# A change to a kernel

A Trainium2 kernel in Tile for eight cores. Each change is traced through the code before it is run; then its result is given, and at the end why.

## The inputs

From the reference program:

~~~python
D_MODEL = 1024
BATCH = 1
SEQ = 1024
DEPTH = 1
CHUNK = 64
N_META = 16
EPS = 1e-6
POOL_GROUPS = 4
POOL_WINDOWS = (2, 4, 8, 16)
POOL_WIDTH = D_MODEL // 4
POOL_GDIM = POOL_WIDTH // POOL_GROUPS
CONV_WIDTH = D_MODEL // 4
CONV_KSIZE = 31
FOX_HEADS = 8
FOX_HEAD_DIM = 64
FOX_WIDTH = FOX_HEADS * FOX_HEAD_DIM
Q_BLOCK = 128
N_BRANCH = 3
IN_SPLITS = (POOL_WIDTH, CONV_WIDTH, CONV_WIDTH, FOX_WIDTH, FOX_WIDTH, FOX_WIDTH, FOX_HEADS, N_BRANCH * D_MODEL)
N_IN = sum(IN_SPLITS)
N_GROUPS = 4
EXPERTS_PER_GROUP = 4
N_EXPERTS = N_GROUPS * EXPERTS_PER_GROUP
TOP_K = 2
EXPERT_HIDDEN = D_MODEL // 4
kernel_name = "hybrid_pool_conv_fox_hmoe_meta"
_drawn_inputs = setup_float32
def setup_float32(seed: int = 0) -> dict:
    key = jax.random.key(0)
    ks = jax.random.split(key, 32)
    f32 = jnp.float32
    nrm = lambda k, shape, s: (jax.random.normal(k, shape, f32) * s).astype(f32)
    D = D_MODEL
    return {
        "x": nrm(ks[0], (BATCH, SEQ, D), 1.0),
        "meta": nrm(ks[1], (N_META, D), 1.0),
        "norm1_g": 1.0 + nrm(ks[2], (DEPTH, D), 0.02),
        "w_in": nrm(ks[3], (DEPTH, D, N_IN), D ** -0.5),
        "b_forget": jax.random.uniform(ks[4], (DEPTH, FOX_HEADS), f32, 1.0, 6.0),
        "pool_w": nrm(ks[5], (DEPTH, POOL_GROUPS, POOL_GDIM, POOL_GDIM), POOL_GDIM ** -0.5),
        "pool_b": nrm(ks[6], (DEPTH, POOL_GROUPS, POOL_GDIM), 0.01),
        "pool_scale": 1.0 + nrm(ks[7], (DEPTH, POOL_WIDTH), 0.1),
        "conv_w": nrm(ks[8], (DEPTH, CONV_KSIZE, CONV_WIDTH), CONV_KSIZE ** -0.5),
        "conv_b": nrm(ks[9], (DEPTH, CONV_WIDTH), 0.01),
        "conv_ln_g": 1.0 + nrm(ks[10], (DEPTH, CONV_WIDTH), 0.02),
        "conv_ln_b": nrm(ks[11], (DEPTH, CONV_WIDTH), 0.01),
        "w_out_a": nrm(ks[12], (DEPTH, POOL_WIDTH, D), POOL_WIDTH ** -0.5),
        "w_out_b": nrm(ks[13], (DEPTH, CONV_WIDTH, D), CONV_WIDTH ** -0.5),
        "w_out_c": nrm(ks[14], (DEPTH, FOX_WIDTH, D), FOX_WIDTH ** -0.5),
        "w_o": nrm(ks[15], (DEPTH, D, D), D ** -0.5),
        "norm2_g": 1.0 + nrm(ks[16], (DEPTH, D), 0.02),
        "router_g": nrm(ks[17], (DEPTH, D, N_GROUPS), D ** -0.5),
        "router_g_b": nrm(ks[18], (DEPTH, N_GROUPS), 0.01),
        "router_e": nrm(ks[19], (DEPTH, D, N_EXPERTS), D ** -0.5),
        "router_e_b": nrm(ks[20], (DEPTH, N_EXPERTS), 0.01),
        "exp_w1": nrm(ks[21], (DEPTH, N_EXPERTS, D, EXPERT_HIDDEN), D ** -0.5),
        "exp_w3": nrm(ks[22], (DEPTH, N_EXPERTS, D, EXPERT_HIDDEN), D ** -0.5),
        "exp_w2": nrm(ks[23], (DEPTH, N_EXPERTS, EXPERT_HIDDEN, D), EXPERT_HIDDEN ** -0.5),
        "final_g": 1.0 + nrm(ks[24], (D,), 0.02),
    }
def setup_float32(seed=0):
    import zlib
    import numpy as np
    out = dict(_drawn_inputs(seed))
    spreads = {}
    factors = {'norm1_g': 2.754,
     'pool_b': 23.799,
     'conv_b': 5.543,
     'conv_ln_g': 16.46,
     'conv_ln_b': 32.451,
     'router_g_b': 20.557,
     'router_e_b': 43.311,
     'final_g': 8.083,
     'norm2_g': 6.217}
    for name, (base, spread) in spreads.items():
        noise = np.random.default_rng([zlib.crc32(name.encode()), seed]).standard_normal(out[name].shape)
        drawn = base * np.exp(spread * noise) if base else spread * noise
        out[name] = __import__('jax').numpy.asarray(drawn.astype(out[name].dtype))
    for name, factor in factors.items():
        out[name] = (out[name] * factor).astype(out[name].dtype)
    return out
def setup_inputs():
    return {k: jnp.asarray(v).astype(jnp.bfloat16) for k, v in setup_float32(0).items()}
~~~

## The kernel

This version passes the check below.

~~~python
import numpy as np
import concourse.bass as bass
import concourse.tile as tile
from concourse import mybir
F32 = mybir.dt.float32
BF = mybir.dt.bfloat16
HF = mybir.dt.float16
ALU = mybir.AluOpType
ACT = mybir.ActivationFunctionType
AX = mybir.AxisListType
GROUPS = [list(range(8))]
EPS = 1e-6
CAP = 64
LIM = CAP
NEG = -1e30
def input_shard_spec():
    return {}
def kernel(tc, ins, outs):
    nc = tc.nc
    out = outs[0]
    from contextlib import ExitStack
    with ExitStack() as es:
        P = es.enter_context(tc.sbuf_pool(name="sb", bufs=1))
        PR = es.enter_context(tc.sbuf_pool(name="rot", bufs=2))
        psA = es.enter_context(tc.psum_pool(name="psA", bufs=2))
        psB = es.enter_context(tc.psum_pool(name="psB", bufs=2))
        psC = es.enter_context(tc.psum_pool(name="psC", bufs=2))
        def T(shape, dt, name, tag=None):
            return P.tile(shape, dt, name=name, tag=tag or name)
        def A2(dt=F32):
            n = 1024 if dt == F32 else 2048
            return psA.tile([128, n], dt, name="pa", tag="pa")
        def B1(dt=F32):
            n = 512 if dt == F32 else 1024
            return psB.tile([128, n], dt, name="pb", tag="pb")
        def C1(dt=F32):
            n = 512 if dt == F32 else 1024
            return psC.tile([128, n], dt, name="pc", tag="pc")
        mm = nc.tensor.matmul
        V, S, G = nc.vector, nc.scalar, nc.gpsimd
        pid = nc.sync.partition_id()
        x = ins["x"]
        w_in = ins["w_in"]
        id_f = T([128, 128], F32, "id_f")
        id_b = T([128, 128], BF, "id_b")
        id_h = T([128, 128], HF, "id_h")
        tri = T([128, 128], F32, "tri")
        stri = T([128, 128], BF, "stri")
        cmask = T([128, 128], BF, "cmask")
        cmaskT = T([128, 128], BF, "cmaskT")
        ones_f = T([128, 128], F32, "ones_f")
        iota = T([128, CAP], F32, "iota")
        mhalf = T([128, 9], F32, "mhalf")
        V.memset(ones_f[:], 1.0)
        V.memset(cmask[:], 0.0)
        V.memset(cmaskT[:], 0.0)
        V.memset(mhalf[:], -0.5)
        ebase = T([128, 9], F32, "ebase")
        V.memset(ebase[:], float(np.e))
        lnw = T([128, 1], F32, "lnw")
        S.activation(lnw[:], ones_f[:, 0:1], ACT.Ln)
        G.affine_select(out=id_f[:], in_=ones_f[:], pattern=[[-1, 128]], compare_op=ALU.is_equal, fill=0.0, base=0, channel_multiplier=1)
        V.tensor_copy(id_b[:], id_f[:])
        V.tensor_copy(id_h[:], id_f[:])
        SYNC = mybir.DependencyInfo(mybir.DependencyClass.Sync, mybir.DependencyReason.DATA)
        chain = []
        def load(dst, src, depth=2):
            d = nc.sync.dma_start(out=dst, in_=src)
            if len(chain) >= depth:
                tc.add_manual_dep(d.ins, chain[-depth].ins.name, SYNC, reason="paced loads")
            chain.append(d)
            return d
        x_all = T([128, 8, 1024], BF, "x_all", "w_o")
        x_own = T([128, 1024], BF, "x_own")
        x_hal = T([32, 1024], BF, "x_hal")
        x_meta = T([16, 1024], BF, "x_meta")
        hm_src = T([32, 1024], BF, "hm_src")
        hmask = T([32, 2], F32, "hmask")
        stage1 = T([8, 128], BF, "stage1")
        stage = T([128, 128], BF, "stage")
        V.memset(hm_src[:], 0.0)
        m_np = np.zeros((8, 32, 2), np.float32)
        m_np[1:, :, 0] = 1.0
        m_np[0, :, 1] = 1.0
        m_dr = nc.inline_tensor(m_np, name="halo_mask_tab")
        wi = w_in[0].rearrange("(k p) n -> p k n", p=128)
        xv = x[0].rearrange("(s p) f -> p s f", p=128)
        w_own = T([128, 8, 194], BF, "w_own")
        bfo = T([128, 1], BF, "bfo")
        w_ab = T([128, 8, 768], BF, "w_ab")
        w_g = [T([128, 8, 1024], BF, "w_g%d" % i) for i in range(3)]
        S.dma_start(out=stage1[:], in_=ins["norm1_g"][0].rearrange("(c p) -> c p", p=128))
        S.dma_start(out=x_meta[:], in_=ins["meta"][:, :])
        for q in range(3):
            nc.sync.dma_start(out=w_own[:, :, q * 64:(q + 1) * 64], in_=wi[:, :, bass.ds(pid * 64 + 768 + q * 512, 64)])
        with nc.allow_non_contiguous_dma(reason="one forget column"):
            nc.sync.dma_start(out=w_own[:, :, 192:193], in_=wi[:, :, bass.ds(pid + 2304, 1)])
        for q in range(4):
            if q == 2:
                nc.sync.dma_start(out=x_own[:], in_=x[0, bass.ds(pid * 128, 128), :])
                nc.sync.dma_start(out=x_hal[:], in_=x[0, bass.ds((pid * 128 + 992) % 1024, 32), :])
                nc.sync.dma_start(out=hm_src[16:32, :], in_=ins["meta"][:, :])
                nc.sync.dma_start(out=hmask[:], in_=m_dr[bass.ds(pid, 1), :, :].rearrange("a p f -> (a p) f"))
            load(x_all[:, 2 * q:2 * q + 2, :], xv[:, 2 * q:2 * q + 2, :], 9)
        nc.sync.dma_start(out=bfo[:], in_=ins["b_forget"][0, bass.ds(pid, 1)].partition_broadcast(128))
        rb_g = T([128, 20], BF, "rb")
        g2bc = T([128, 1024], BF, "g2bc", "x_meta")
        w_r = T([128, 8, 20], BF, "w_r")
        pw = T([128, 2, 128], BF, "pw")
        V.memset(pw[:], 0.0)
        V.memset(stage[:], 0.0)
        for c in range(2):
            load(w_ab[:, :, c * 384:(c + 1) * 384], wi[:, :, c * 384:(c + 1) * 384])
        wos = T([128, 1024], BF, "wos")
        nc.sync.dma_start(out=wos[:], in_=ins["w_o"][0, bass.ds(pid * 128, 128), :])
        load(w_r[:, :, 0:4], ins["router_g"][0].rearrange("(k p) n -> p k n", p=128))
        load(w_r[:, :, 4:20], ins["router_e"][0].rearrange("(k p) n -> p k n", p=128))
        for g6 in range(6):
            load(w_g[g6 // 2][:, :, (g6 % 2) * 512:(g6 % 2 + 1) * 512], wi[:, :, 2312 + g6 * 512:2312 + (g6 + 1) * 512])
        w_oab = T([128, 2, 2, 1024], BF, "w_oab")
        w_oa, w_ob = w_oab[:, 0], w_oab[:, 1]
        w_oc = T([128, 4, 1024], BF, "w_oc")
        w_o = T([128, 8, 1024], BF, "w_o")
        load(w_oa, ins["w_out_a"][0].rearrange("(k p) n -> p k n", p=128))
        load(w_ob, ins["w_out_b"][0].rearrange("(k p) n -> p k n", p=128))
        load(w_oc[:], ins["w_out_c"][0].rearrange("(k p) n -> p k n", p=128))
        wov = ins["w_o"][0].rearrange("(k p) n -> p k n", p=128)
        load(w_o[:, 0:4], wov[:, 0:4])
        load(w_o[:, 4:8], wov[:, 4:8])
        load(g2bc[:], ins["norm2_g"][0].partition_broadcast(128))
        e13 = T([128, 2, 2, 8, 256], BF, "e13", "w_g0")
        e1, e3 = e13[:, 0], e13[:, 1]
        e2 = T([128, 2, 2, 1024], BF, "e2", "w_oab")
        for e in range(2):
            load(e1[:, e], ins["exp_w1"][0, bass.ds(pid + 8 * e, 1)].rearrange("a (k p) n -> p (a k) n", p=128))
            load(e3[:, e], ins["exp_w3"][0, bass.ds(pid + 8 * e, 1)].rearrange("a (k p) n -> p (a k) n", p=128))
        for e in range(2):
            load(e2[:, e], ins["exp_w2"][0, bass.ds(pid + 8 * e, 1)].rearrange("a (k p) n -> p (a k) n", p=128))
        fgbc = T([128, 1024], BF, "fgbc", "wos")
        load(fgbc[:], ins["final_g"][:].partition_broadcast(128))
        G.affine_select(out=tri[:], in_=ones_f[:], pattern=[[1, 128]], compare_op=ALU.is_ge, fill=0.0, base=0, channel_multiplier=-1)
        G.affine_select(out=cmask[:], in_=cmask[:], pattern=[[-1, 128]], compare_op=ALU.is_ge, fill=NEG, base=0, channel_multiplier=1)
        G.affine_select(out=cmaskT[:], in_=cmaskT[:], pattern=[[1, 128]], compare_op=ALU.is_ge, fill=NEG, base=0, channel_multiplier=-1)
        G.iota(iota[:], pattern=[[1, CAP]], base=1000, channel_multiplier=0, allow_small_or_imprecise_dtypes=True)
        V.tensor_tensor(out=stri[:], in0=tri[:], in1=id_f[:], op=ALU.subtract)
        pwarm = A2()
        for i in range(6):
            mm(pwarm[:, 0:128], id_f[:], id_f[:], start=True, stop=True, skip_group_check=True)
        def warm(n):
            for _ in range(n):
                mm(pwarm[:, 512:1024], id_b[:], id_b[:].unsqueeze(1).to_broadcast([128, 4, 128]), start=True, stop=True, skip_group_check=True)
        def rsqrt(dst, src, n, scale, w=1):
            t = P.tile([128, w], F32, name="rs_t%d" % rsqrt.k)
            rsqrt.k += 1
            V.tensor_scalar(out=t[0:n], in0=src, scalar1=scale, scalar2=EPS, op0=ALU.mult, op1=ALU.add)
            G.tensor_tensor(out=dst, in0=t[0:n], in1=mhalf[0:n, 0:w], op=ALU.pow)
        rsqrt.k = 0
        vecT = T([128, 128], F32, "vecT")
        pv = B1(BF)
        nc.tensor.transpose(pv[:, 0:8], stage1[:], id_b[0:8, 0:8])
        g1T = T([128, 8], F32, "g1T")
        V.tensor_copy(g1T[:], pv[:, 0:8])
        def vec(nme, i):
            if nme == "norm1_g":
                return g1T[:, i:i + 1]
            k = rows[nme] + i
            return vecT[:, k:k + 1]
        wq = T([128, 8, 194], HF, "wq")
        wl = T([128, 8, 128], HF, "wl")
        wt32 = T([128, 8, 193], F32, "wt32", "t1")
        g1b = g1T[:].unsqueeze(2)
        xT = T([128, 8, 1040], BF, "xT")
        junk = T([128, 1024], BF, "junk")
        junk2 = T([128, 1024], BF, "junk2")
        ss = T([128, 12], F32, "ss")
        V.memset(ss[:, 8:9], 1.0)
        rstd_a = T([128, 9], F32, "rstd_a")
        qT = T([97, 1024], HF, "qT")
        kT = T([97, 1040], HF, "kT")
        V.memset(qT[64:96, :], 8.0)
        V.memset(kT[64:96, :], 0.0)
        V.memset(kT[96:97, :], 8.0)
        vt = T([128, 9, 66], HF, "vt")
        V.memset(vt[:, :, 64:66], 1.0)
        rep = T([128, 1040], F32, "rep")
        z = T([128, 9], F32, "z")
        za = T([128, 9], F32, "za")
        zm = T([128, 9], F32, "zm")
        zt = T([128, 9, 2], F32, "zt")
        V.memset(zt[:], 0.0)
        lf = T([128, 9], F32, "lf")
        def xpose(s):
            px = C1(BF) if s % 2 else B1(BF)
            pxv = px[:].rearrange("p (k t) -> p k t", k=8)
            for k in range(8):
                nc.tensor.transpose(pxv[:, k, :], x_all[:, s, k * 128:(k + 1) * 128], id_b[:])
            V.tensor_copy(xT[:, :, s * 128:(s + 1) * 128], pxv)
        def square(s, e):
            if e is S:
                S.activation(junk[:], x_all[:, s, :], ACT.Square, accum_out=ss[:, s:s + 1])
            else:
                e.scalar_tensor_tensor(out=junk2[:], in0=x_all[:, s, :], scalar=1.0, in1=x_all[:, s, :], op0=ALU.mult, op1=ALU.mult,
                                       accum_out=ss[:, s:s + 1])
        pqks = {}
        reps = {}
        def qk_mm(h, c0, c1, i_):
            n = c1 - c0
            if i_ == 0:
                pqks[h] = A2()
            for k in range(8):
                mm(pqks[h][:, 0:n], (wq, wl)[i_][:, k, 0:128], xT[:, k, c0:c1], start=(i_ == 0 and k == 0), stop=(i_ == 1 and k == 7))
        def rep_mm(h, c0, c1):
            prep_ = C1()
            for s in range(c0 // 128, (c1 + 127) // 128):
                n = min(128, c1 - s * 128)
                mm(prep_[:, s * 128 - c0:s * 128 - c0 + n], rstd_a[0:n, s:s + 1].to_broadcast([n, 128]), id_f[0:n, 0:n], start=True, stop=True,
                   skip_group_check=True)
            S.copy(rep[:, c0:c1], prep_[:, 0:c1 - c0])
        def qk_out(h, c0, c1):
            n = c1 - c0
            V.tensor_tensor(out=kT[0:64, c0:c1], in0=pqks[h][64:128, 0:n], in1=rep[64:128, c0:c1], op=ALU.mult)
            if h < 2:
                V.tensor_tensor(out=qT[0:64, c0:c1], in0=pqks[h][0:64, 0:n], in1=rep[0:64, c0:c1], op=ALU.mult)
        pvs = {}
        def vproj(t0, t1_):
            pvs[t0] = B1()
            for s in range(t0, t1_):
                n = 128 if s < 8 else 16
                for k in range(8):
                    mm(pvs[t0][0:n, (s - t0) * 66:(s - t0) * 66 + 66], xT[:, k, s * 128:s * 128 + n], wq[:, k, 128:194], start=(k == 0), stop=(k == 7),
                       skip_group_check=True)
        def vout(t0, t1_):
            pv3 = pvs[t0][:, 0:330].rearrange("p (a b) -> p a b", a=5)
            parts = [(128, t0, min(t1_, 8))] + ([(16, 8, 9)] if t1_ == 9 else [])
            for n, a_, b_ in parts:
                rb_ = rstd_a[0:n, a_:b_].unsqueeze(2)
                V.tensor_tensor(out=zt[0:n, a_:b_, :], in0=pv3[0:n, a_ - t0:b_ - t0, 64:66], in1=rb_.to_broadcast([n, b_ - a_, 2]), op=ALU.mult)
            c = slice(t0, t1_)
            V.scalar_tensor_tensor(out=z[:, c], in0=zt[:, c, 0], scalar=bfo[:], in1=zt[:, c, 1], op0=ALU.add, op1=ALU.add)
            V.tensor_scalar(out=zm[:, c], in0=z[:, c], scalar1=0.0, scalar2=None, op0=ALU.min)
            V.scalar_tensor_tensor(out=za[:, c], in0=zm[:, c], scalar=2.0, in1=z[:, c], op0=ALU.mult, op1=ALU.subtract)
            vout.last = G.tensor_tensor(out=za[:, c], in0=ebase[:, c], in1=za[:, c], op=ALU.pow)
            S.activation(za[:, c], za[:, c], ACT.Ln, bias=1.0)
            for n, a_, b_ in parts:
                rb_ = rstd_a[0:n, a_:b_].unsqueeze(2)
                V.tensor_tensor(out=vt[0:n, a_:b_, 0:64], in0=pv3[0:n, a_ - t0:b_ - t0, 0:64], in1=rb_.to_broadcast([n, b_ - a_, 64]), op=ALU.mult)
            V.tensor_tensor(out=lf[:, c], in0=zm[:, c], in1=za[:, c], op=ALU.subtract)
        uh = T([128, 8, 160], HF, "uh")
        ul = T([128, 8, 160], HF, "ul")
        rstd = T([128, 1], F32, "rstd")
        rstd_h = T([32, 1], F32, "rstd_h")
        scn = T([128, 8], F32, "scn")
        F9 = T([128, 9], F32, "F9")
        F27 = T([128, 9, 2], HF, "F27")
        ET = mybir.EngineType
        tmp_h = T([128, 8, 160], F32, "tmp_h", "th")
        hal, hal2 = x_hal, hm_src
        xTo = T([128, 8, 128], BF, "xTo")
        with tc.manual_schedule(engines={ET.PE, ET.Activation, ET.DVE, ET.Pool}):
            V.tensor_tensor(out=wt32[:], in0=w_own[:, :, 0:193], in1=g1b.to_broadcast([128, 8, 193]), op=ALU.mult)
            S.copy(wq[:, :, 0:193], wt32[:])
            warm(10)
            xpose(0)
            xpose(1)
            square(0, S)
            square(1, S)
            V.tensor_tensor(out=wq[:, :, 193:194], in0=wt32[:, :, 192:193], in1=wq[:, :, 192:193], op=ALU.subtract)
            G.tensor_tensor(out=wl[:], in0=wt32[:, :, 0:128], in1=wq[:, :, 0:128], op=ALU.subtract)
            warm(2)
            xpose(2)
            xpose(3)
            square(2, S)
            square(3, V)
            pxo = C1(BF)
            for k in range(8):
                nc.tensor.transpose(pxo[:, k * 128:(k + 1) * 128], x_own[:, k * 128:(k + 1) * 128], id_b[:])
            V.tensor_tensor(out=tmp_h[:, :, 32:160], in0=pxo[:].rearrange("p (k t) -> p k t", k=8), in1=g1b.to_broadcast([128, 8, 128]), op=ALU.mult)
            V.tensor_copy(xTo[:], pxo[:].rearrange("p (k t) -> p k t", k=8))
            qk_mm(0, 0, 512, 0)
            rsqrt(rstd_a[:, 0:4], ss[:, 0:4], 128, 1.0 / 1024, 4)
            xpose(4)
            xpose(5)
            square(4, S)
            square(5, S)
            rep_mm(0, 0, 512)
            xpose(6)
            xpose(7)
            px2 = C1(BF)
            px2v = px2[:, 0:128].rearrange("p (k t) -> p k t", k=8)
            for k in range(8):
                nc.tensor.transpose(px2v[:, k, :], x_meta[:, k * 128:(k + 1) * 128], id_b[0:16, 0:16])
            V.tensor_copy(xT[:, :, 1024:1040], px2v)
            S.activation(junk[0:16], x_meta[:], ACT.Square, accum_out=ss[0:16, 8:9])
            square(6, V)
            square(7, S)
            rsqrt(rstd_a[:, 4:9], ss[:, 4:9], 128, 1.0 / 1024, 5)
            qk_mm(0, 0, 512, 1)
            vproj(0, 4)
            vproj(4, 9)
            qk_out(0, 0, 512)
            vout(0, 4)
            qk_mm(1, 512, 1024, 0)
            vout(4, 9)
            V.tensor_tensor_scan(out=scn[:], data0=ones_f[:, 0:8], data1=lf[:, 0:8], initial=0.0, op0=ALU.mult, op1=ALU.add)
            pF = B1()
            mm(pF[:, 0:9], tri[:], lf[:], start=True, stop=False, skip_group_check=True)
            mm(pF[:, 0:8], ones_f[0:16, :], lf[0:16, 8:9].to_broadcast([16, 8]), start=False, stop=False, skip_group_check=True)
            mm(pF[:, 1:8], ones_f[:], scn[:, 0:7], start=False, stop=True, skip_group_check=True)
            V.tensor_scalar(out=F9[:], in0=pF[:, 0:9], scalar1=-1.0, scalar2=60000.0, op0=ALU.mult, op1=ALU.min)
            V.tensor_copy(F27[:, :, 0], F9[:])
            V.tensor_tensor(out=F27[:, :, 1], in0=F9[:], in1=F27[:, :, 0], op=ALU.subtract)
            rep_mm(1, 512, 1024)
            rep_mm(2, 1024, 1040)
            S.activation(lnw[:], za[:, 8:9], ACT.Exp)
            S.activation(junk[:], x_own[:], ACT.Square, accum_out=ss[:, 9:10])
            V.tensor_scalar(out=hal2[:], in0=hm_src[:], scalar1=hmask[:, 1:2], scalar2=None, op0=ALU.mult)
            V.scalar_tensor_tensor(out=hal[:], in0=x_hal[:], scalar=hmask[:, 0:1], in1=hal2[:], op0=ALU.mult, op1=ALU.add)
            S.activation(junk[0:32], hal[:], ACT.Square, accum_out=ss[0:32, 10:11])
            qk_mm(1, 512, 1024, 1)
            qk_mm(2, 1024, 1040, 0)
            qk_mm(2, 1024, 1040, 1)
            pN = B1(HF)
            for s in range(8):
                nc.tensor.transpose(pN[0:2, s * 128:s * 128 + 128], F27[:, s, :], id_h[:])
            pN2 = B1(HF)
            nc.tensor.transpose(pN2[0:2, 0:16], F27[0:16, 8, :], id_h[0:16, 0:16])
            S.copy(kT[64:66, 0:512], pN[0:2, 0:512])
            V.tensor_copy(kT[64:66, 512:1024], pN[0:2, 512:1024])
            V.tensor_copy(kT[64:66, 1024:1040], pN2[0:2, 0:16])
            qk_out(1, 512, 1024)
            V.tensor_tensor(out=kT[0:64, 1024:1040], in0=pqks[2][64:128, 0:16], in1=rep[64:128, 1024:1040], op=ALU.mult)
            pxh = C1(BF)
            for k in range(8):
                nc.tensor.transpose(pxh[:, k * 32:(k + 1) * 32], hal[:, k * 128:(k + 1) * 128], id_b[0:32, 0:32])
        V.tensor_tensor(out=tmp_h[:, :, 0:32], in0=pxh[:, 0:256].rearrange("p (k t) -> p k t", k=8), in1=g1b.to_broadcast([128, 8, 32]), op=ALU.mult)
        rsqrt(rstd[:], ss[:, 9:10], 128, 1.0 / 1024)
        rsqrt(rstd_h[:], ss[0:32, 10:11], 32, 1.0 / 1024)
        pr_bc = C1()
        mm(pr_bc[:, 0:32], rstd_h[:].to_broadcast([32, 128]), id_f[0:32, 0:32], start=True, stop=True, skip_group_check=True)
        mm(pr_bc[:, 32:160], rstd[:].to_broadcast([128, 128]), id_f[:], start=True, stop=True, skip_group_check=True)
        V.tensor_tensor(out=tmp_h[:], in0=tmp_h[:], in1=pr_bc[:, 0:160].unsqueeze(1).to_broadcast([128, 8, 160]), op=ALU.mult)
        S.copy(uh[:], tmp_h[:])
        G.tensor_tensor(out=ul[:], in0=tmp_h[:], in1=uh[:], op=ALU.subtract)
        last_pow = vout.last
        rows = {}
        r = 0
        for nme, cnt in (("norm2_g", 8), ("pool_b", 2), ("pool_scale", 2),
                         ("conv_b", 2), ("conv_ln_g", 2), ("conv_ln_b", 2), ("conv_w", 62)):
            rows[nme] = r
            if nme == "pool_b":
                src = ins[nme][0].rearrange("a b -> (a b)").rearrange("(c p) -> c p", p=128)
            elif nme == "conv_w":
                src = ins[nme][0].rearrange("k (c p) -> (k c) p", p=128)
            else:
                src = ins[nme][0].rearrange("(c p) -> c p", p=128)
            d = G.dma_start(out=stage[r:r + cnt, :], in_=src)
            tc.add_manual_dep(d.ins, last_pow.ins.name, SYNC, reason="late small loads")
            r += cnt
        for g in range(4):
            c, h = g // 2, g % 2
            d = G.dma_start(out=pw[h * 64:h * 64 + 64, c, h * 64:h * 64 + 64], in_=ins["pool_w"][0, g])
            tc.add_manual_dep(d.ins, last_pow.ins.name, SYNC, reason="late small loads")
        G.dma_start(out=rb_g[:, 0:4], in_=ins["router_g_b"][0].partition_broadcast(128))
        G.dma_start(out=rb_g[:, 4:20], in_=ins["router_e_b"][0].partition_broadcast(128))
        oS = T([128, 8, 104], HF, "oS")
        pv2_ = C1(BF)
        nc.tensor.transpose(pv2_[:, 0:128], stage[:], id_b[:])
        V.tensor_copy(vecT[:], pv2_[:, 0:128])
        gw32 = T([128, 8, 20], F32, "gw32")
        gwr = T([128, 8, 40], HF, "gwr")
        V.tensor_tensor(out=gw32[:], in0=w_r[:], in1=vecT[:, 0:8].unsqueeze(2).to_broadcast([128, 8, 20]), op=ALU.mult)
        V.tensor_copy(gwr[:, :, 0:20], gw32[:])
        V.tensor_tensor(out=gwr[:, :, 20:40], in0=gw32[:], in1=gwr[:, :, 0:20], op=ALU.subtract)
        pwo = C1(BF)
        for k in range(8):
            nc.tensor.transpose(pwo[:, k * 128:(k + 1) * 128], wos[:, k * 128:(k + 1) * 128], id_b[:])
        wosT = T([128, 8, 128], BF, "wosT", "junk2")
        S.copy(wosT[:], pwo[:].rearrange("p (k t) -> p k t", k=8))
        plw = C1()
        for k in range(8):
            mm(plw[:, 0:40], wosT[:, k, :], gwr[:, k, :], start=(k == 0), stop=(k == 7), skip_group_check=True)
        for k in range(8):
            mm(plw[:, 40:80], xTo[:, k, :], gwr[:, k, :], start=(k == 0), stop=(k == 7), skip_group_check=True)
        lw = T([128, 80], F32, "lw")
        V.tensor_copy(lw[:], plw[:, 0:80])
        worf = T([128, 20], F32, "worf")
        worp = T([128, 40], HF, "worp")
        lgx = T([128, 20], F32, "lgx")
        V.tensor_tensor(out=worf[:], in0=lw[:, 0:20], in1=lw[:, 20:40], op=ALU.add)
        V.tensor_tensor(out=lgx[:], in0=lw[:, 40:60], in1=lw[:, 60:80], op=ALU.add)
        V.tensor_copy(worp[:, 0:20], worf[:])
        V.tensor_tensor(out=worp[:, 20:40], in0=worf[:], in1=worp[:, 0:20], op=ALU.subtract)
        G.tensor_copy(oS[:, :, 64:104], worp[:].unsqueeze(1).to_broadcast([128, 8, 40]))
        mxs = T([128, 8], F32, "mxs")
        mxm = T([128, 8], F32, "mxm")
        nm16 = T([128, 8], HF, "nm16")
        oR = T([128, 8, 104], HF, "oR")
        den = T([128, 8, 1], F32, "den")
        for half in (0, 1):
            i0 = half * 4
            pSm = B1()
            for i in range(i0, i0 + 4):
                mm(pSm[:, (i - i0) * 16:(i - i0) * 16 + 16], qT[0:96, i * 128:(i + 1) * 128], kT[0:96, 1024:1040], start=True, stop=True,
                   skip_group_check=True)
            V.reduce_max(mxm[:, i0:i0 + 4], pSm[:, 0:64].rearrange("p (a b) -> p a b", a=4), axis=AX.X)
            for i in range(i0, i0 + 4):
                W = 128 * (i + 1)
                pS = A2()
                for a in range(0, W, 512):
                    b = min(W, a + 512)
                    mm(pS[:, a:b], qT[0:96, i * 128:(i + 1) * 128], kT[0:96, a:b], start=True, stop=(b < W), skip_group_check=True)
                    if b == W:
                        mm(pS[:, W - 128:W], id_b[:], cmask[:], start=False, stop=True, skip_group_check=True)
                V.reduce_max(mxs[:, i:i + 1], pS[:, 0:W], axis=AX.X)
            V.tensor_tensor(out=mxs[:, i0:i0 + 4], in0=mxs[:, i0:i0 + 4], in1=mxm[:, i0:i0 + 4], op=ALU.max)
            V.tensor_scalar(out=nm16[:, i0:i0 + 4], in0=mxs[:, i0:i0 + 4], scalar1=-0.125, scalar2=None, op0=ALU.mult)
            pM = B1(HF)
            for i in range(4):
                nc.tensor.transpose(pM[0:1, i * 128:(i + 1) * 128], nm16[:, i0 + i:i0 + i + 1], id_h[:])
            V.tensor_copy(qT[96:97, i0 * 128:i0 * 128 + 512], pM[0:1, 0:512])
        for half in (0, 1):
            i0 = half * 4
            pos = {}
            for j0 in list(range(0, i0 + 4, 2)) + [8]:
                pST = A2()
                pe_ = T([128, 1024], HF, "pe%d_%d" % (j0, half), "pe%d" % j0)
                off = 0
                n = 128 if j0 < 8 else 16
                for j in ((j0, j0 + 1) if j0 < 8 else (8,)):
                    qa = max(i0, j) if j < 8 else i0
                    Q = (i0 + 4 - qa) * 128
                    mm(pST[0:n, off:off + Q], kT[:, j * 128:j * 128 + n], qT[:, qa * 128:(i0 + 4) * 128], start=True, stop=(j < i0 or j == 8),
                       skip_group_check=True)
                    if i0 <= j < 8:
                        mm(pST[:, off:off + 128], id_b[:], cmaskT[:], start=False, stop=True, skip_group_check=True)
                    pos[j] = (n, qa, pe_, off)
                    off += Q
                S.activation(pe_[0:n, 0:off], pST[0:n, 0:off], ACT.Exp, scale=0.125)
            po = B1()
            for i in range(i0, i0 + 4):
                lst = [8] + list(range(i + 1))
                for m_, j in enumerate(lst):
                    n, qa, pe_, off = pos[j]
                    c_ = off + (i - qa) * 128
                    mm(po[:, (i - i0) * 65:(i - i0) * 65 + 65], pe_[0:n, c_:c_ + 128], vt[0:n, j, 0:65],
                       start=(m_ == 0), stop=(m_ == len(lst) - 1), skip_group_check=True)
            pov = po[:, 0:260].rearrange("p (a b) -> p a b", a=4)
            V.reciprocal(den[:, i0:i0 + 4, :], pov[:, :, 64:65])
            V.tensor_tensor(out=oS[:, i0:i0 + 4, 0:64], in0=pov[:, :, 0:64], in1=den[:, i0:i0 + 4, :].to_broadcast([128, 4, 64]), op=ALU.mult)
        def exchange(dst, src, pat, kind, n=1):
            with tc.collective(replica_groups=GROUPS, shared_outs=[dst], sems=1) as cc:
                (recv,) = cc.sems
                inc = cc.remote_dma_broadcast_einops(dst, src, remote_sem=recv, **{kind: pat})
                cc.wait_inc(recv, inc, acquire=[dst])
        exchange(oR[:], oS[:], "R p S f -> S p R f", "rearrange")
        ab = T([128, 2, 160], F32, "ab")
        th = T([128, 2, 160], F32, "th2")
        glu = T([128, 2, 160], F32, "glu")
        def abproj(ch):
            pc = C1()
            for src_i, u in enumerate((uh, ul)):
                for k in range(8):
                    mm(pc[:, 0:160], w_ab[:, k, ch * 128:(ch + 1) * 128], u[:, k, :], start=(src_i == 0 and k == 0),
                       stop=(src_i == 1 and k == 7))
            return pc
        for c in (1, 0):
            pbg = abproj(4 + c)
            S.activation(th[:, c, :], pbg[:, 0:160], ACT.Tanh, scale=0.5)
            pbv = abproj(2 + c)
            V.scalar_tensor_tensor(out=glu[:, c, :], in0=th[:, c, :], scalar=1.0, in1=pbv[:, 0:160], op0=ALU.add, op1=ALU.mult)
        cacc = T([128, 2, 128], F32, "cacc")
        cac2 = T([128, 128], F32, "cac2")
        hv = T([128, 6], F32, "hv")
        for n_, (nme, f_) in enumerate((("conv_b", 2.0), ("conv_ln_g", 0.25), ("conv_ln_b", 0.5))):
            V.tensor_scalar(out=hv[:, 2 * n_:2 * n_ + 2], in0=vecT[:, rows[nme]:rows[nme] + 2], scalar1=f_, scalar2=None, op0=ALU.mult)
        diag = T([128, 31, 128], BF, "diag", "xT")
        cw1 = vecT[:, rows["conv_w"]:rows["conv_w"] + 62].rearrange("p (k c) -> p k c", c=2)[:, :, 1:2]
        for k0, k1 in ((0, 16), (16, 31)):
            G.tensor_tensor(out=diag[:, k0:k1, :], in0=id_b[:].unsqueeze(1).to_broadcast([128, k1 - k0, 128]),
                            in1=cw1[:, k0:k1].to_broadcast([128, k1 - k0, 128]), op=ALU.mult)
        gh = T([128, 160], HF, "gh")
        gl = T([128, 160], HF, "gl")
        S.copy(gh[:], glu[:, 1, :])
        V.tensor_tensor(out=gl[:], in0=glu[:, 1, :], in1=gh[:], op=ALU.subtract)
        pcv = B1()
        for k in range(31):
            mm(pcv[:, 0:128], diag[:, k, :], gh[:, 2 + k:130 + k], start=(k == 0), stop=False)
            mm(pcv[:, 0:128], diag[:, k, :], gl[:, 2 + k:130 + k], start=False, stop=(k == 30))
        S.activation(cacc[:, 1, :], pcv[:, 0:128], ACT.Identity, bias=hv[:, 1:2])
        V.tensor_scalar(out=cacc[:, 0, :], in0=glu[:, 0, 2:130], scalar1=vec("conv_w", 0), scalar2=hv[:, 0:1],
                        op0=ALU.mult, op1=ALU.add)
        V.tensor_scalar(out=cac2[:], in0=glu[:, 0, 3:131], scalar1=vec("conv_w", 2), scalar2=None, op0=ALU.mult)
        for k in range(2, 31):
            acc = cac2[:] if k % 2 else cacc[:, 0, :]
            V.scalar_tensor_tensor(out=acc, in0=glu[:, 0, 2 + k:130 + k], scalar=vec("conv_w", k * 2), in1=acc, op0=ALU.mult, op1=ALU.add)
        V.tensor_tensor(out=cacc[:, 0, :], in0=cacc[:, 0, :], in1=cac2[:], op=ALU.add)
        def split(name, src, shape, fast=False):
            h = T(shape, HF, name + "_h")
            l = T(shape, HF, name + "_l")
            if fast:
                S.copy(h[:], src)
                V.tensor_tensor(out=l[:], in0=src, in1=h[:], op=ALU.subtract)
            else:
                G.tensor_copy(h[:], src)
                G.tensor_tensor(out=l[:], in0=src, in1=h[:], op=ALU.subtract)
            return h, l
        csq = T([128, 2, 128], F32, "csq", "dif")
        S.activation(csq[:], cacc[:], ACT.Square)
        pst = B1()
        for i_, src in enumerate((cacc, csq)):
            for c in range(2):
                mm(pst[:, i_:i_ + 1], src[:, c, :], ones_f[:, 0:1], start=(c == 0), stop=(c == 1), skip_group_check=True)
        cst = T([128, 6], F32, "cst")
        V.tensor_scalar(out=cst[:, 0:2], in0=pst[:, 0:2], scalar1=1.0 / 256, scalar2=None, op0=ALU.mult)
        V.tensor_tensor(out=cst[:, 2:3], in0=cst[:, 0:1], in1=cst[:, 0:1], op=ALU.mult)
        V.tensor_tensor(out=cst[:, 2:3], in0=cst[:, 1:2], in1=cst[:, 2:3], op=ALU.subtract)
        rsqrt(cst[:, 3:4], cst[:, 2:3], 128, 0.25)
        V.scalar_tensor_tensor(out=cst[:, 4:5], in0=cst[:, 0:1], scalar=-1.0, in1=cst[:, 3:4], op0=ALU.mult, op1=ALU.mult)
        prep = B1()
        mm(prep[:, 0:128], cst[:, 3:4].to_broadcast([128, 128]), id_f[:], start=True, stop=True, skip_group_check=True)
        mm(prep[:, 128:256], cst[:, 4:5].to_broadcast([128, 128]), id_f[:], start=True, stop=True, skip_group_check=True)
        zc = T([128, 2, 128], F32, "zc", "glu")
        V.tensor_tensor(out=zc[:], in0=cacc[:], in1=prep[:, 0:128].unsqueeze(1).to_broadcast([128, 2, 128]), op=ALU.mult)
        V.tensor_tensor(out=zc[:], in0=zc[:], in1=prep[:, 128:256].unsqueeze(1).to_broadcast([128, 2, 128]), op=ALU.add)
        yc_ = T([128, 2, 128], F32, "ycv")
        tc_ = T([128, 2, 128], F32, "tcv")
        for c in range(2):
            V.tensor_scalar(out=yc_[:, c, :], in0=zc[:, c, :], scalar1=hv[:, 2 + c:3 + c], scalar2=hv[:, 4 + c:5 + c],
                            op0=ALU.mult, op1=ALU.add)
        S.activation(tc_[:], yc_[:], ACT.Tanh)
        V.scalar_tensor_tensor(out=yc_[:], in0=tc_[:], scalar=1.0, in1=yc_[:], op0=ALU.add, op1=ALU.mult)
        yh, yl = split("ycs", yc_[:], [128, 2, 128], True)
        for c in range(2):
            pa_ = abproj(c)
            S.copy(ab[:, c, :], pa_[:, 0:160])
        s2 = T([128, 2, 160], F32, "s2")
        s4 = T([128, 2, 160], F32, "s4")
        s8 = T([128, 160], F32, "s8")
        s16 = T([128, 160], F32, "s16")
        G.tensor_tensor(out=s2[:, :, 1:160], in0=ab[:, 0:2, 1:160], in1=ab[:, 0:2, 0:159], op=ALU.add)
        G.tensor_tensor(out=s4[:, :, 3:160], in0=s2[:, :, 3:160], in1=s2[:, :, 1:158], op=ALU.add)
        G.tensor_tensor(out=s8[:, 7:160], in0=s4[:, 1, 7:160], in1=s4[:, 1, 3:156], op=ALU.add)
        G.tensor_tensor(out=s16[:, 15:160], in0=s8[:, 15:160], in1=s8[:, 7:152], op=ALU.add)
        dif = T([128, 2, 128], F32, "dif")
        for pr0, c, st, wd in ((0, 0, s2[0:64, 0, 32:160], 2), (64, 0, s4[64:128, 0, 32:160], 4),
                               (0, 1, s8[0:64, 32:160], 8), (64, 1, s16[64:128, 32:160], 16)):
            V.scalar_tensor_tensor(out=dif[pr0:pr0 + 64, c, :], in0=st, scalar=1.0 / wd, in1=ab[pr0:pr0 + 64, c, 32:160],
                                   op0=ALU.mult, op1=ALU.subtract)
        dh, dl = split("dif", dif[:], [128, 2, 128])
        ypool = T([128, 2, 128], F32, "ypool")
        for c in range(2):
            pp = B1()
            mm(pp[:, 0:128], pw[:, c, :], dh[:, c, :], start=True, stop=False)
            mm(pp[:, 0:128], pw[:, c, :], dl[:, c, :], start=False, stop=True)
            V.tensor_scalar(out=ypool[:, c, :], in0=pp[:, 0:128], scalar1=vec("pool_b", c), scalar2=vec("pool_scale", c),
                            op0=ALU.add, op1=ALU.mult)
        yph, ypl = split("ypool", ypool[:], [128, 2, 128])
        gt = T([128, 3, 8, 128], F32, "gt", "w_ab")
        for b in (1, 0, 2):
            for hf in range(2):
                pg = C1()
                for ct in range(4):
                    ch = hf * 4 + ct
                    for k in range(8):
                        mm(pg[:, ct * 128:(ct + 1) * 128], w_g[b][:, k, ch * 128:(ch + 1) * 128], uh[:, k, 32:160], start=(k == 0), stop=(k == 7),
                           skip_group_check=True)
                S.activation(gt[:, b, hf * 4:hf * 4 + 4, :].rearrange("p a b -> p (a b)"), pg[:], ACT.Tanh, scale=0.5)
        t1 = T([128, 1024], F32, "t1")
        t2 = T([128, 1024], F32, "t2", "rep")
        def gated(b, dst, items):
            for hf in range(2):
                pa = C1()
                for ct in range(4):
                    ch = hf * 4 + ct
                    for n_, (w, u) in enumerate(items):
                        mm(pa[:, ct * 128:(ct + 1) * 128], w[:, ch * 128:(ch + 1) * 128], u, start=(n_ == 0), stop=(n_ == len(items) - 1),
                           skip_group_check=True)
                V.scalar_tensor_tensor(out=dst[:, hf * 512:(hf + 1) * 512], in0=gt[:, b, hf * 4:hf * 4 + 4, :].rearrange("p a b -> p (a b)"),
                                       scalar=1.0, in1=pa[:], op0=ALU.add, op1=ALU.mult)
        gated(0, t1, [(w_oa[:, c], u[:, c, :]) for c in range(2) for u in (yph, ypl)])
        gated(1, t2, [(w_ob[:, c], u[:, c, :]) for u in (yh, yl) for c in range(2)])
        for hf in range(2):
            sl = slice(hf * 512, (hf + 1) * 512)
            V.tensor_tensor(out=t1[:, sl], in0=t1[:, sl], in1=t2[:, sl], op=ALU.add)
        oT = T([128, 4, 128], HF, "oT")
        poT = B1(HF)
        for h in range(8):
            nc.tensor.transpose(poT[(h % 2) * 64:(h % 2) * 64 + 64, (h // 2) * 128:(h // 2) * 128 + 128], oR[:, h, 0:64], id_h[:])
        V.tensor_copy(oT[:].rearrange("p a b -> p (a b)"), poT[:, 0:512])
        mg = T([128, 1024], F32, "mg", "th")
        mh = T([128, 8, 128], HF, "mh", "qT")
        ml = T([128, 8, 128], HF, "ml", "kT")
        mhf, mlf = (t_[:].rearrange("p a b -> p (a b)") for t_ in (mh, ml))
        gated(2, mg, [(w_oc[:, j], oT[:, j, :]) for j in range(4)])
        for hf in range(2):
            sl = slice(hf * 512, (hf + 1) * 512)
            V.tensor_tensor(out=mhf[:, sl], in0=mg[:, sl], in1=t1[:, sl], op=ALU.add)
            G.tensor_tensor(out=mg[:, sl], in0=mg[:, sl], in1=t1[:, sl], op=ALU.add)
            G.tensor_tensor(out=mlf[:, sl], in0=mg[:, sl], in1=mhf[:, sl], op=ALU.subtract)
        pmx = A2()
        plg = B1()
        for h in range(2):
            sl = slice(h * 512, (h + 1) * 512)
            for k in range(8):
                mm(pmx[:, sl], mh[:, k, :], w_o[:, k, sl], start=(k == 0), stop=(k == 7), skip_group_check=True)
        for k in range(8):
            mm(plg[:, 0:40], mh[:, k, :], oR[:, k, 64:104], start=(k == 0), stop=False, skip_group_check=True)
        for k in range(8):
            mm(plg[:, 0:20], ml[:, k, :], oR[:, k, 64:84], start=False, stop=(k == 7), skip_group_check=True)
        h2 = T([128, 1024], F32, "h2")
        ss2 = T([128, 2], F32, "ss2")
        for h in range(2):
            sl = slice(h * 512, (h + 1) * 512)
            V.scalar_tensor_tensor(out=h2[:, sl], in0=pmx[:, sl], scalar=0.5, in1=x_own[:, sl], op0=ALU.mult, op1=ALU.add)
            S.activation(junk[:, sl], h2[:, sl], ACT.Square, accum_out=ss2[:, h:h + 1])
        V.tensor_tensor(out=ss[:, 11:12], in0=ss2[:, 0:1], in1=ss2[:, 1:2], op=ALU.add)
        rstd2 = T([128, 1], F32, "rstd2")
        rsqrt(rstd2[:], ss[:, 11:12], 128, 1.0 / 1024)
        lgr = T([128, 20], F32, "lgr")
        V.scalar_tensor_tensor(out=lgr[:], in0=plg[:, 20:40], scalar=0.5, in1=lgx[:], op0=ALU.mult, op1=ALU.add)
        V.scalar_tensor_tensor(out=lgr[:], in0=plg[:, 0:20], scalar=0.5, in1=lgr[:], op0=ALU.mult, op1=ALU.add)
        v_bf = T([128, 1024], BF, "v_bf", "hm_src")
        hg = T([128, 1024], F32, "hg", "t1")
        for h in range(2):
            sl = slice(h * 512, (h + 1) * 512)
            G.tensor_tensor(out=hg[:, sl], in0=h2[:, sl], in1=g2bc[:, sl], op=ALU.mult)
            S.activation(v_bf[:, sl], hg[:, sl], ACT.Copy, scale=rstd2[:])
        def keep_warm(src, n):
            pz = A2()
            for _ in range(n):
                mm(pz[:, 0:512], id_b[:], src, start=True, stop=True, skip_group_check=True)
        keep_warm(junk[:, 512:1024], 9)
        R = T([128, 128], F32, "rt")
        lg = R[:, 0:20]
        V.scalar_tensor_tensor(out=lg, in0=lgr[:], scalar=rstd2[:], in1=rb_g[:], op0=ALU.mult, op1=ALU.add)
        gm, ngm, gsum, gw, nm1, den2 = (R[:, 20 + i:21 + i] for i in range(6))
        oh, ge, a4, wj = (R[:, 32 + 4 * i:36 + 4 * i] for i in range(4))
        sel, comb, posm = (R[:, 64 + 16 * i:80 + 16 * i] for i in range(3))
        es8 = R[:, 48:56]
        top = R[:, 56:64]
        V.memset(es8, NEG)
        asb = T([128, 16], BF, "asb")
        V.reduce_max(gm, lg[:, 0:4], axis=AX.X)
        V.tensor_scalar(out=oh, in0=lg[:, 0:4], scalar1=gm, scalar2=None, op0=ALU.is_equal)
        ohb = oh.unsqueeze(2).to_broadcast([128, 4, 4])
        V.tensor_tensor(out=sel.rearrange("p (g j) -> p g j", g=4), in0=lg[:, 4:20].rearrange("p (g j) -> p g j", g=4), in1=ohb, op=ALU.mult)
        V.reduce_sum(es8[:, 0:4], sel.rearrange("p (g j) -> p j g", g=4), axis=AX.X)
        V.max(out=top, in_=es8)
        V.tensor_scalar(out=a4, in0=es8[:, 0:4], scalar1=top[:, 1:2], scalar2=None, op0=ALU.is_ge)
        V.tensor_tensor(out=asb[:].rearrange("p (g j) -> p g j", g=4), in0=ohb, in1=a4.unsqueeze(1).to_broadcast([128, 4, 4]), op=ALU.mult)
        ppos = B1()
        mm(ppos[:, 0:16], stri[:], asb[:], start=True, stop=True)
        V.scalar_tensor_tensor(out=posm, in0=asb[:], scalar=1000.0, in1=ppos[:, 0:16], op0=ALU.mult, op1=ALU.add)
        oneh = T([128, 16, CAP], BF, "oneh", "wl")
        for h in range(2):
            es_ = slice(h * 8, h * 8 + 8)
            V.tensor_tensor(out=oneh[:, es_, :], in0=iota[:].unsqueeze(1).to_broadcast([128, 8, CAP]),
                            in1=posm[:, es_].unsqueeze(2).to_broadcast([128, 8, CAP]), op=ALU.is_equal)
        V.tensor_scalar(out=ngm, in0=gm, scalar1=-1.0, scalar2=None, op0=ALU.mult)
        V.tensor_scalar(out=nm1, in0=top[:, 0:1], scalar1=-1.0, scalar2=None, op0=ALU.mult)
        S.activation(ge, lg[:, 0:4], ACT.Exp, bias=ngm, accum_out=gsum)
        S.activation(wj, es8[:, 0:4], ACT.Exp, bias=nm1)
        V.scalar_tensor_tensor(out=wj, in0=wj, scalar=1.0, in1=a4, op0=ALU.mult, op1=ALU.mult, accum_out=den2)
        V.tensor_tensor(out=gw, in0=den2, in1=gsum, op=ALU.mult)
        V.reciprocal(gw, gw)
        V.tensor_scalar(out=wj, in0=wj, scalar1=gw, scalar2=None, op0=ALU.mult)
        V.tensor_tensor(out=comb.rearrange("p (g j) -> p g j", g=4), in0=ohb, in1=wj.unsqueeze(1).to_broadcast([128, 4, 4]), op=ALU.mult)
        ohf = oneh[:].rearrange("p e s -> p (e s)")
        disp = T([128, 2, 8, 512], BF, "disp", "w_g1")
        mrv = T([128, 2, 8, 512], BF, "mrv", "w_g2")
        def exchange2(dst, src, pat):
            with tc.collective(replica_groups=GROUPS, shared_outs=[dst[0], dst[1]], sems=2) as cc:
                incs = [cc.remote_dma_broadcast_einops(dst[i], src[i], remote_sem=cc.sems[i], rearrange=pat) for i in range(2)]
                for i in range(2):
                    cc.wait_inc(cc.sems[i], incs[i], acquire=[dst[i]])
        n_ = 0
        for h in range(2):
            for k in range(8):
                pd = B1() if n_ % 2 else C1()
                mm(pd[:], v_bf[:, k * 128:(k + 1) * 128], ohf[:, h * 512:(h + 1) * 512], start=True, stop=True)
                o = disp[:, h, :, k * 64:(k + 1) * 64]
                i_ = pd[:].rearrange("p (a b) -> p a b", a=8)
                if n_ % 2:
                    S.copy(o, i_)
                else:
                    V.tensor_copy(o, i_)
                n_ += 1
        exchange2([mrv[:, 0], mrv[:, 1]], [disp[:, 0], disp[:, 1]], "R p S f -> S p R f")
        wt = T([128, 16, CAP], BF, "wt", "wq")
        G.tensor_tensor(out=wt[:], in0=oneh[:], in1=comb.unsqueeze(2).to_broadcast([128, 16, CAP]), op=ALU.mult)
        wtT = T([128, 8, 128], BF, "wtT")
        pw_ = B1(BF)
        for e in range(16):
            a, c = e // 8, e % 8
            nc.tensor.transpose(pw_[a * 64:a * 64 + 64, c * 128:(c + 1) * 128], wt[:, e, :], id_b[:])
        V.tensor_copy(wtT[:].rearrange("p a b -> p (a b)"), pw_[:])
        keep_warm(disp[:, 1, 7, :], 6)
        ones_b = T([128, 128], BF, "ones_b")
        V.memset(ones_b[:], 1.0)
        pcnt = B1()
        mm(pcnt[:, 0:16], ones_b[:], asb[:], start=True, stop=True)
        cnt = T([1, 17], mybir.dt.int32, "cnt")
        cntm = T([1, 1], F32, "cntm")
        V.tensor_copy(cnt[:, 0:16], pcnt[0:1, 0:16])
        V.reduce_max(cntm[:], pcnt[0:1, 0:16], axis=AX.X)
        V.tensor_copy(cnt[:, 16:17], cntm[:])
        n_max = nc.values_load(cnt[0:1, 16:17], min_val=0, max_val=128)
        with tc.If(n_max > LIM):
            over = T([128, 16], F32, "over")
            V.tensor_scalar(out=over[:], in0=posm, scalar1=1000.0 + LIM - 0.5, scalar2=None, op0=ALU.is_ge)
            V.tensor_tensor(out=over[:], in0=over[:], in1=comb, op=ALU.mult)
            vT = T([128, 8, 128], BF, "vT", "junk2")
            pvt = B1(BF)
            for k in range(8):
                nc.tensor.transpose(pvt[:, k * 128:(k + 1) * 128], v_bf[:, k * 128:(k + 1) * 128], id_b[:])
            V.tensor_copy(vT[:], pvt[:].rearrange("p (k t) -> p k t", k=8))
            f13 = T([128, 2, 8, 256], BF, "f13", "w_ab")
            f2 = T([128, 2, 1024], BF, "f2", "th")
            hT = T([128, 2, 128], BF, "hT", "dif")
            wcol = T([128, 1], F32, "wcol")
            with tc.For_i(0, 16) as e:
                n_e = nc.values_load(cnt[0:1, bass.ds(e, 1)], min_val=0, max_val=128)
                with tc.If(n_e > LIM):
                    for i, nme in enumerate(("exp_w1", "exp_w3")):
                        nc.sync.dma_start(out=f13[:, i], in_=ins[nme][0, bass.ds(e, 1)].rearrange("a (k p) n -> p (a k) n", p=128))
                    nc.sync.dma_start(out=f2[:], in_=ins["exp_w2"][0, bass.ds(e, 1)].rearrange("a (k p) n -> p (a k) n", p=128))
                    V.tensor_copy(wcol[:], over[:, bass.ds(e, 1)])
                    for m in range(2):
                        p1, p3 = B1(), C1()
                        for i, pp in enumerate((p1, p3)):
                            for k in range(8):
                                mm(pp[:, 0:128], f13[:, i, k, m * 128:(m + 1) * 128], vT[:, k, :], start=(k == 0), stop=(k == 7))
                        sl_ = PR.tile([128, 512], F32, name="silu_o", tag="silu")
                        S.activation(sl_[:, 0:128], p1[:, 0:128], ACT.Silu)
                        V.tensor_tensor(out=hT[:, m, :], in0=p3[:, 0:128], in1=sl_[:, 0:128], op=ALU.mult)
                    py_ = A2()
                    for h in range(2):
                        sl = slice(h * 512, (h + 1) * 512)
                        for m in range(2):
                            mm(py_[:, sl], hT[:, m, :], f2[:, m, sl], start=(m == 0), stop=(m == 1))
                    V.scalar_tensor_tensor(out=h2[:], in0=py_[:], scalar=wcol[:], in1=h2[:], op0=ALU.mult, op1=ALU.add)
        he = T([128, 2, 2, 512], BF, "he", "rep")
        for e in range(2):
            mrk = mrv[:, e].rearrange("p s (k c) -> p s k c", k=8)
            for m in range(2):
                p1, p3 = B1(), C1()
                for w, pp in ((e1, p1), (e3, p3)):
                    for k in range(8):
                        mm(pp[:], w[:, e, k, m * 128:(m + 1) * 128], mrk[:, :, k, :], start=(k == 0), stop=(k == 7))
                sl_ = PR.tile([128, 512], F32, name="silu", tag="silu")
                S.activation(sl_[:], p1[:], ACT.Silu)
                V.tensor_tensor(out=he[:, e, m, :], in0=p3[:], in1=sl_[:], op=ALU.mult)
        ysn = T([128, 2, 8, 512], BF, "ysn", "w_o")
        yrv = T([128, 2, 8, 512], BF, "yrv", "xT")
        for h in range(2):
            for s_ in range(8):
                py = B1() if s_ % 2 else C1()
                for m in range(2):
                    for e in range(2):
                        mm(py[e * 64:(e + 1) * 64, :], he[:, e, m, s_ * 64:(s_ + 1) * 64],
                           e2[:, e, m, h * 512:(h + 1) * 512], start=(m == 0), stop=(m == 1), skip_group_check=True)
                if s_ % 2:
                    S.copy(ysn[:, h, s_, :], py[:])
                else:
                    V.tensor_copy(ysn[:, h, s_, :], py[:])
        exchange2([yrv[:, 0], yrv[:, 1]], [ysn[:, 0], ysn[:, 1]], "R p S f -> S p R f")
        keep_warm(ysn[:, 1, 6, :], 6)
        pyo = A2()
        h3 = T([128, 1024], F32, "h3", "t1")
        ss3 = T([128, 3], F32, "ss3")
        for h in range(2):
            sl = slice(h * 512, (h + 1) * 512)
            for j in range(8):
                mm(pyo[:, sl], wtT[:, j, :], yrv[:, h, j, :], start=(j == 0), stop=(j == 7))
            V.tensor_tensor(out=h3[:, sl], in0=h2[:, sl], in1=pyo[:, sl], op=ALU.add)
            S.activation(junk[:, sl], h3[:, sl], ACT.Square, accum_out=ss3[:, h:h + 1])
        V.tensor_tensor(out=ss3[:, 2:3], in0=ss3[:, 0:1], in1=ss3[:, 1:2], op=ALU.add)
        rstd3 = T([128, 1], F32, "rstd3")
        rsqrt(rstd3[:], ss3[:, 2:3], 128, 1.0 / 1024)
        of = T([128, 1024], BF, "of", "x_hal")
        V.scalar_tensor_tensor(out=of[:], in0=h3[:], scalar=rstd3[:], in1=fgbc[:], op0=ALU.mult, op1=ALU.mult)
        oall = T([128, 8, 1024], BF, "oall", "w_g1")
        exchange(oall[:], of[:], "R p f -> S p R f", "repeat")
        nc.sync.dma_start(out=out[0].rearrange("(s p) f -> p s f", p=128), in_=oall[:])
~~~

## The check

Each version is built for the chip and then run in the instruction-level simulator with its race detector on. The run must end, and the outputs must be finite and agree with the reference within bounds. A version can fail by a data race, a semaphore race, a deadlock, NaN or inf, wrong values, a read of memory that it has not written, or a refusal by the build. The simulator fills memory that was never written with NaN and refuses most reads of bytes that still belong to an earlier tile. Tile gives a tile its slot at its first write; tiles of one tag take their slots in the order in which the code first writes them, while other ready work may be reordered; a deadlock over slots is found when the kernel is built. The race detector takes semaphore waits and drains, with what follows from them, as order. Queue order serves between TensorE's matmuls and transposes, except in the row-tile case below; on another engine it does not order a compute instruction's write after an earlier compute instruction's read, whatever the distance. It also counts as data races, when nothing orders them, two engines on one PSUM bank and 32-partition quadrant, reads included; two matmuls from different row tiles of one tiling mode into one bank and quadrant; and two Pool instructions in which different Q7 cores both read or both write the same 16 partitions, the cores being counted from each operand's start partition. A wait on an engine's compute instruction covers its earlier compute instructions. Most reads of SBUF or PSUM bytes last written under another tensor's name are refused, padding included.

## Change 1, to the kernel above

~~~diff
--- before.py
+++ after.py
@@ -2,6 +2,7 @@
 import concourse.bass as bass
 import concourse.tile as tile
 from concourse import mybir
+from concourse.libnrt import PhysicalAddress, get_dma_mask_from_physical, logical_to_physical_core_id
 F32 = mybir.dt.float32
 BF = mybir.dt.bfloat16
 HF = mybir.dt.float16
@@ -780,5 +781,16 @@
         of = T([128, 1024], BF, "of", "x_hal")
         V.scalar_tensor_tensor(out=of[:], in0=h3[:], scalar=rstd3[:], in1=fgbc[:], op0=ALU.mult, op1=ALU.mult)
         oall = T([128, 8, 1024], BF, "oall", "w_g1")
-        exchange(oall[:], of[:], "R p f -> S p R f", "repeat")
+        with tc.collective(replica_groups=GROUPS, shared_outs=[oall[:]], sems=1) as cc:
+            (recv,) = cc.sems
+            for arm in tc.SwitchCoreId([ET.Pool], n=128):
+                chip = arm.logical - arm.logical % 8
+                phys = [logical_to_physical_core_id(chip + r, arm.node_id_4) for r in range(8)]
+                root = PhysicalAddress.from_phys(phys[0], node_id=arm.node_id_4)
+                rank = arm.logical % 8
+                cc.remote_dma(oall[:, rank, :], of[:], remote_sem=recv, pid=root.pnc, routing_id=root.rid,
+                              dma_engine_mask=get_dma_mask_from_physical(phys[rank], phys[0]))
+                if rank == 0:
+                    n_arr = sum(bin(get_dma_mask_from_physical(p, phys[0])).count("1") for p in phys)
+                    cc.wait_inc(recv, n_arr, acquire=[oall[:]])
         nc.sync.dma_start(out=out[0].rearrange("(s p) f -> p s f", p=128), in_=oall[:])
~~~

### Trace

1. The diff has two hunks.
 - Hunk 1 imports `PhysicalAddress`, `get_dma_mask_from_physical` and `logical_to_physical_core_id`. It touches no buffer.
 - Hunk 2 replaces `exchange(oall[:], of[:], "R p f -> S p R f", "repeat")` with an open-coded collective. It keeps `shared_outs=[oall[:]]` and `sems=1`, and adds a per-core switch on Pool with `n=128` arms. Each arm holds one `cc.remote_dma` into `oall[:, rank, :]`, and the arms with `rank == 0` also hold a `cc.wait_inc`. Buffers: `of` (tag `x_hal`) and `oall` (tag `w_g1`). No PSUM bank, shape or tag changes.
 - The closing `nc.sync.dma_start(out=..., in_=oall[:])` is unchanged and stands outside the switch.

2. Names. `ET` is bound earlier by `ET = mybir.EngineType`, so `ET.Pool` resolves. `arm`, `chip`, `phys`, `root`, `rank` and `n_arr` are all bound in the loop before use. `n_arr` is computed only under `rank == 0` and used only there. The imported helpers' bodies are left out. Nothing printed makes the names fail.

3. Operand shapes. `of` is [128, 1024] bf16, 2048 bytes per partition. `oall[:, rank, :]` is [128, 1024] bf16, at byte `rank * 2048` within a 16384-byte row. For rank 0 the bytes are 0 to 2047, for rank 3 they are 6144 to 8191, for rank 7 they are 14336 to 16383. The destination slices are disjoint and together fill one `oall`. Both sides are SBUF, start at element-aligned bytes and step partitions in dim 0 only. No space grows, since both tiles existed with the same tags.

4. Which core receives? In the arm for logical core 0, `chip = 0`, `phys` lists cores 0 to 7, and `root` is the address of `phys[0]`. For logical core 3, `chip = 3 - 3 = 0`, `rank = 3`, and `root` is again built from `phys[0]`. For logical core 7 the same holds with `rank = 7`. Every arm passes `pid=root.pnc, routing_id=root.rid`, so all eight writes go to one core, the one of rank 0. Core 3 sends its block into core 0's `oall[:, 3, :]` and sends nothing to itself or to cores 1, 2, 4 to 7. The replaced call had the pattern `"R p f -> S p R f"`: each sender's block went to every receiver `S`, at index `R`.

5. Semaphore count on core 0. Is `n_arr` the number of increments that arrive? The senders use masks `get_dma_mask_from_physical(phys[rank], phys[0])` for ranks 0 to 7, and the waiter sums the popcount of the same call over all eight `p in phys`. With one increment per participating engine, the two totals match whatever each mask holds. The Trainium skill's page on DMA says each participating engine posts a strongly ordered +1 after its own data, and that only the full count means everything landed; waiting for the sum over all eight senders meets that. Whether `cc.remote_dma` raises the remote semaphore by exactly one per mask bit is inside the builder and left out. On the printed lines the count is consistent.

6. Could the wait be met by other increments? `recv` is the collective's own semaphore, and only these eight writes name it. A partial count cannot reach the full sum, because every sender contributes once. No ambiguity shows.

7. Do the remote writes into core 0's `oall` hit live bytes? The tag `w_g1` passes from `w_g[1]` to `disp` to `oall`. On core 0, `disp` was read by the second exchange's sends and by `keep_warm(disp[:, 1, 7, :], 6)`. A sender must know that core 0 has finished with those bytes. `shared_outs=[oall[:]]` is still declared to the collective, which is where readiness of the receiver is arranged; its code is left out, and the declaration is identical to the helper's. No fault can be read here.

8. Sending `of`. It is written whole by the `V.scalar_tensor_tensor(out=of[:], ...)` just above, all 128 partitions and 1024 columns, before the send. It is not overwritten afterwards. Its bytes under that name are complete.

9. Deadlock. Cores 1 to 7 have no `wait_inc` in their arm, so they do not wait on a semaphore that nobody raises. Core 0 waits for eight sends, its own among them, and that send precedes the wait in its arm. No cycle appears.

10. Who writes `oall` on cores 1 to 7? The only lines naming `oall` are its creation, the collective, `cc.remote_dma(oall[:, rank, :], ...)`, the `acquire=[oall[:]]` in the rank-0 arm, and the final DMA. By step 4, all `remote_dma` writes land on core 0. So on core 5, for example, no instruction of any core ever writes the 128 x 16384 bytes of `oall`.

11. Who reads it there? `nc.sync.dma_start(out=out[0].rearrange("(s p) f -> p s f", p=128), in_=oall[:])` is not guarded by `rank` or by the switch. Core 5 therefore reads all eight blocks, `oall[:, 0]` to `oall[:, 7]`, each 2048 bytes per partition.

12. What do those bytes hold? `oall` is [128, 8, 1024] bf16, 16384 bytes. The tag's previous tile is `disp`, [128, 2, 8, 512] bf16, 2 * 8 * 512 * 2 = 16384 bytes, at the same slot. Its loop over `h` and `k` writes every `disp[:, h, :, k * 64:(k + 1) * 64]`, so the whole slot was last written under the name `disp`. The check refuses most reads of bytes last written under another tensor's name. The read on cores 1 to 7 is such a read, in full.

13. Could the read be harmless because only core 0's output counts? Even if so, the DMA itself executes on the other cores and its source bytes still belong to `disp`. Could `shared_outs` count as a write of the local `oall`? It is a declaration for dependencies; no data moves to those bytes, so their last writer stays `disp`. The suspicion stands: the refusal falls at the DMA's source read. Were the read allowed, the outputs of cores 1 to 7 would be finite dispatch data, not the result.

14. Order on core 0. The wait acquires `oall[:]` and the output DMA reads `oall[:]`, so Tile has the dependency to carry to the sync queue. Core 0's output is complete and in the right row order, block `s` at rows `128 s` onward.

15. Weighing. The gather to rank 0 is coherent by itself: disjoint slices, matching count, no cycle. The fault is the unguarded store on the seven cores that no longer receive anything, and it occurs on every schedule. The forecast is a refused read of another tile's bytes, `disp` under `oall`, at the last DMA. Wrong values are second, if the read were let through. A pass would need the non-root stores not to be checked at all.

Verdict before the run: it reads memory that it has not written, or goes out of bounds (chance of passing: 10 in 100).

### Result

The version read memory that it had not written, or went out of bounds.

~~~text
concourse.bass_interp.WorkerFailure: Worker process crashed during simulation: 2 (exit code 1), 3 (exit code 1), 4 (exit code 1), 5 (exit code 1), 7 (exit code 1), 8 (exit code 1)
Worker 2 raised RuntimeError: Attempt to read data for sbuf tensor oall_1968 (id: 167) accessed memory that's potentially conflicting with
- disp_1537 (line 30, id: 140)
(The other workers' errors are in this exception's `raised`, and on stderr.)
~~~

## Trying a fix

Steps 10 to 12 found this: the refused tensor is `oall`, and the conflicting one is `disp` of tag `w_g1`. Worker 2 is likely core 1, with workers counted from one. The repair tried here is to confine the final read to rank 0, the only receiver.

~~~diff
--- before.py
+++ after.py
@@ -794,3 +794,5 @@
                     n_arr = sum(bin(get_dma_mask_from_physical(p, phys[0])).count("1") for p in phys)
                     cc.wait_inc(recv, n_arr, acquire=[oall[:]])
-        nc.sync.dma_start(out=out[0].rearrange("(s p) f -> p s f", p=128), in_=oall[:])
+        for arm in tc.SwitchCoreId([ET.Pool], n=128):
+            if arm.logical % 8 == 0:
+                G.dma_start(out=out[0].rearrange("(s p) f -> p s f", p=128), in_=oall[:])
~~~

Only the rank-0 arm now reads `oall`, and that read still waits for all eight sends, so no core reads bytes of `disp`. The store moves to the Pool queue because the switch branches that engine. The main risk is that cores 1 to 7 leave `out` unwritten, which fails if their outputs are compared. A second risk is that the switch refuses empty arms. The gather's count and the space totals do not change. Chance of passing: 57 in 100.

The patched version passed the check.

The run shows that, with the store confined to rank 0, the check passes; the patched version was not run on a chip. The patch cures the fault and keeps the gather. It gives up the store of `out` on cores 1 to 7 and moves rank 0's store from the sync queue to Pool. The pass also shows that neither risk named in the forecast made the check fail. A switch that branches the sync engine, with the store left on its queue, might serve as well.

## Why change 1 failed

The deciding rule, that most reads of bytes last written under another tensor's name are refused, comes from the check. Before the change the broadcast wrote all of `oall` on every core, so the unguarded store read only received blocks.

A chip would raise no such refusal, but by the code those seven cores would store old dispatch data as their output (not run).

The trace in hindsight. The forecast was right. Steps 4, 10, 11 and 12 decided it.

Step 9's "Core 0 waits for eight sends, its own among them, and that send precedes the wait in its arm" is false as mechanism: `cc.wait_inc` executes nothing by default; later accesses of `oall` on that core wait for the count. The same step's "Cores 1 to 7 have no `wait_inc` in their arm, so they do not wait" is false as a reason too: the output DMA stands after the join, where it waits for the largest count announced in any arm, and the join pads the other cores up to that count. Its conclusion of no cycle is unaffected.

Steps 2, 5 and 7 rested on left-out helper and collective code. The patched version keeps the same sends, masks and `n_arr` and passes, which settles the doubt over the count in step 5 for the simulator. Its pass also answers the case in step 13 that only core 0's output counts: the check accepts a version in which the other cores store none. The byte sums of steps 3 and 12 recount correctly.

To carry over. When an all-to-all broadcast is replaced by a gather to one core, check that every later read of the destination is confined to that core or reads only bytes that the reading core's tile has received or written in some other way; otherwise the slot there still holds its previous tile.
